# A change to a kernel

A Trainium2 kernel in Tile. Each change is traced through the code before it is run; then its result is given, and at the end why.

## The inputs

From the reference program:

~~~python
D_MODEL = 1024
BATCH = 1
SEQ = 1024
DEPTH = 1
CHUNK = 64
Q_BLOCK = 128
PLE_DIM = 256
D_MIX = D_MODEL
D_ATTN = D_MIX // 2
D_CONV = D_MIX - D_ATTN
N_HEADS_A = 4
HEAD_DIM_V = D_ATTN // N_HEADS_A
HEAD_DIM_QK = HEAD_DIM_V // 2
CONV_WIDTH = 3
N_IN_PARTS = 8
D_IN = 4 * D_ATTN + 4 * D_CONV
EPS = 1e-6
SUBLN_EPS = 1e-5
kernel_name = "hybrid_diffattn_shortconv_chunk_causal"
_drawn_inputs = setup_inputs
def setup_inputs(seed: int = 0) -> dict:
    key = jax.random.key(seed)
    ks = jax.random.split(key, 16)
    f32 = jnp.float32
    x = jax.random.normal(ks[0], (BATCH, SEQ, D_MODEL), f32)
    p = jax.random.normal(ks[1], (DEPTH, BATCH, SEQ, PLE_DIM), f32)
    pre_norm_gain = 1.0 + 0.02 * jax.random.normal(ks[2], (DEPTH, D_MODEL), f32)
    w_in = jax.random.normal(ks[3], (DEPTH, D_MODEL, D_IN), f32) * D_MODEL ** -0.5
    lambda_q1 = 0.1 * jax.random.normal(ks[4], (DEPTH, HEAD_DIM_QK), f32)
    lambda_k1 = 0.1 * jax.random.normal(ks[5], (DEPTH, HEAD_DIM_QK), f32)
    lambda_q2 = 0.1 * jax.random.normal(ks[6], (DEPTH, HEAD_DIM_QK), f32)
    lambda_k2 = 0.1 * jax.random.normal(ks[7], (DEPTH, HEAD_DIM_QK), f32)
    subln_gain = 1.0 + 0.02 * jax.random.normal(ks[8], (DEPTH, HEAD_DIM_V), f32)
    conv_w = jax.random.normal(ks[9], (DEPTH, CONV_WIDTH, D_CONV), f32) * CONV_WIDTH ** -0.5
    w_out = jax.random.normal(ks[10], (DEPTH, D_MIX, D_MODEL), f32) * D_MIX ** -0.5
    post_norm_gain = 1.0 + 0.02 * jax.random.normal(ks[11], (DEPTH, D_MODEL), f32)
    w_ple_proj = jax.random.normal(ks[12], (DEPTH, PLE_DIM, D_MODEL), f32) * PLE_DIM ** -0.5
    ple_norm_gain = 1.0 + 0.02 * jax.random.normal(ks[13], (DEPTH, D_MODEL), f32)
    w_ple_gate = jax.random.normal(ks[14], (DEPTH, D_MODEL, D_MODEL), f32) * D_MODEL ** -0.5
    return {"x": x, "p": p, "pre_norm_gain": pre_norm_gain, "w_in": w_in,
            "lambda_q1": lambda_q1, "lambda_k1": lambda_k1, "lambda_q2": lambda_q2,
            "lambda_k2": lambda_k2, "subln_gain": subln_gain, "conv_w": conv_w,
            "w_out": w_out, "post_norm_gain": post_norm_gain, "w_ple_proj": w_ple_proj,
            "ple_norm_gain": ple_norm_gain, "w_ple_gate": w_ple_gate}
def setup_inputs(seed=0):
    import zlib
    import numpy as np
    out = dict(_drawn_inputs(seed))
    spreads = {}
    factors = {'lambda_k1': 4.078,
     'lambda_q2': 4.304,
     'subln_gain': 19.92,
     'post_norm_gain': 13.525,
     'ple_norm_gain': 27.516}
    for name, (base, spread) in spreads.items():
        noise = np.random.default_rng([zlib.crc32(name.encode()), seed]).standard_normal(out[name].shape)
        drawn = base * np.exp(spread * noise) if base else spread * noise
        out[name] = __import__('jax').numpy.asarray(drawn.astype(out[name].dtype))
    for name, factor in factors.items():
        out[name] = (out[name] * factor).astype(out[name].dtype)
    return out
~~~

## The kernel

This version passes the check below. Parts that the changes do not touch are left out, as marked.

~~~python
from contextlib import ExitStack
import numpy as np
import concourse.bacc as bacc
import concourse.bass as bass
import concourse.tile as tile
from concourse import mybir
from concourse._compat import with_exitstack
from concourse.bass_utils import run_bass_kernel_spmd
from concourse.masks import make_identity
F32 = mybir.dt.float32
F32R = mybir.dt.float32r
AF = mybir.ActivationFunctionType
ALU = mybir.AluOpType
AX = mybir.AxisListType
PSUM = bass.MemoryType.PSUM
DRAM = bass.MemoryType.DRAM
P = 128
S = 1024
D = 1024
NT = S // P
KT = D // P
HALF = 512
H = 4
# ... lines 24 to 49 stand in the diff
        return ps_s.tile([P, HALF], F32, tag="s", bufs=3, name=name)
    def bank_p(name):
        return ps_s.tile([P, HALF], F32, tag="p", bufs=2, name=name)
    def bank_t(name):
        return ps_s.tile([P, HALF], F32, tag="t", bufs=2, name=name)
    ident = const.tile([P, P], F32, name="ident")
    make_identity(nc, ident)
    fold = const.tile([P, P], F32, name="fold")
    own = const.tile([P, 4], F32, name="own")
    nhalf = const.tile([P, 16], F32, name="nhalf")
    G.memset(nhalf, -0.5)
    sm = const.tile([P, 37], F32, name="sm")
    subg = const.tile([P, 1], F32, name="subg")
    rs_e = const.tile([P, 32], F32, name="rs_e")
    def col(base, k):
        return sm[:, base + k:base + k + 1]
    def split(hi, lo, src, scale=None, lo_eng=None):
        if scale is None:
            A.copy(out=hi, in_=src)
            (lo_eng or V).tensor_tensor(out=lo, in0=src, in1=hi.bitcast(F32), op=sub)
        else:
            return (A.activation(out=hi, in_=src, func=AF.Copy, scale=scale),
                    V.scalar_tensor_tensor(out=lo, in0=src, scalar=scale, in1=hi.bitcast(F32), op0=mult, op1=sub))
    def rsqrt(out, ssq, n, eps):
        V.tensor_scalar(out=out, in0=ssq, scalar1=1.0 / n, scalar2=eps, op0=mult, op1=add)
        G.tensor_tensor(out=out, in0=out, in1=nhalf[:, :ssq.shape[-1]], op=ALU.pow)
    def mm3(ps, ah, al, bh, bl, first, last):
        T.matmul(out=ps, lhsT=ah, rhs=bh, start=first, stop=False)
        T.matmul(out=ps, lhsT=ah, rhs=bl, start=False, stop=False)
        T.matmul(out=ps, lhsT=al, rhs=bh, start=False, stop=last)
    def column_sums(acc, pool, extra=None):
        flip = pool.tile([P, HALF], F32, tag="flip", name="flip")
        V.transpose(out=flip, in_=acc)
        part = tiny.tile([P, 32], F32, tag="part", name="part")
        V.tensor_reduce(out=part[:, 0:16], in_=flip.rearrange("p (f r) -> p f r", r=32), axis=AX.X, op=add)
        if extra is not None:
            V.tensor_tensor(out=part[:, 16:32].rearrange("p (t f) -> p t f", t=4),
                            in0=extra.unsqueeze(2).broadcast_to([P, 4, 4]),
                            in1=own.unsqueeze(1).broadcast_to([P, 4, 4]), op=mult)
        n = 16 if extra is None else 32
        ms = bank_t("ms")
        T.matmul(out=ms[:, :n], lhsT=fold, rhs=part[:, :n], start=True, stop=True)
# ... lines 92 to 125 stand in the diff
            nc.sync.dma_start(out=lam_in.rearrange("p a b -> p (a b)"), in_=lams.partition_broadcast(P))
            for m in range(2):
                V.tensor_tensor(out=lam_in[:, 2 * m], in0=lam_in[:, 2 * m], in1=lam_in[:, 2 * m + 1], op=mult)
                V.tensor_reduce(out=lam_e[:, m:m + 1], in_=lam_in[:, 2 * m], axis=AX.X, op=add)
# ... lines 130 to 138 stand in the diff
                s.qs = qk.tile([P, 2, S], F32R, tag="qs", name="qs")
                s.ks = qk.tile([P, 2, 2, S], F32R, tag="ks", name="ks")
                s.bias = qk.tile([P, S], F32, tag="bias", name="bias")
                G.iota(s.bias, pattern=[[-1, S]], base=S - P, channel_multiplier=1, allow_small_or_imprecise_dtypes=True)
                G.tensor_scalar(out=s.bias, in0=s.bias, scalar1=-SLOPES[h], scalar2=None, op0=mult)
                near = s.bias[:, S - P:]
                V.scalar_tensor_tensor(out=near, in0=near, scalar=-1.0, in1=near, op0=mult, op1=ALU.min)
                V.memset(s.bias[0:64, S - 64:S], -SLOPES[h] * BIG)
# ... lines 147 to 184 stand in the diff
                qi = slice(i * P, i * P + P)
                nm = tiny.tile([P, 4], F32, tag="nm", name="nm")
                l = tiny.tile([P, 2], F32, tag="l", name="l")
                first = min(W, HALF) if W - HALF >= 256 or W <= HALF else W - 256
                chunks = [(0, first), (first, W - first)][:1 if W <= HALF else 2]
                low = [3.0e38] * 2
                pr = [ap.tile([P, S], F32, tag=f"p{ii}", name=f"p{ii}"), a2.tile([P, S], F32, tag="p1", name="p1")]
                for ci, (c0, n) in enumerate(chunks):
                    nn = max(256, n)
                    c = slice(c0, c0 + nn)
                    b0 = S - W + c0
                    banks = [bank_s(f"s{m}") for m in range(2)]
                    for m in range(2):
                        for part in range(2):
                            T.matmul(out=banks[m][:, :nn], lhsT=s.qs[:, m, qi], rhs=s.ks[:, m, part, c],
                                     start=part == 0, stop=part == 1)
                    for m in range(2):
                        new = nm[:, 2 * m + ci:2 * m + ci + 1]
                        V.tensor_tensor_reduce(out=pr[m][:, c0:c0 + n], in0=banks[m][:, :n], in1=s.bias[:, b0:b0 + n],
                                               scale=-1.0, scalar=low[m], op0=add, op1=ALU.min, accum_out=new)
                        low[m] = new
                for m in range(2):
                    A.activation(out=pr[m][:, :W], in_=pr[m][:, :W], func=AF.Exp, scale=-1.0, bias=low[m],
                                 accum_out=l[:, m:m + 1])
                if ii == 0:
                    s.r0 = tiny.tile([P, 4], F32, tag="r0", name="r0")
                rl = tiny.tile([P, 1], F32, tag="rl", name="rl")
                V.reciprocal(out=s.r0[:, ii:ii + 1], in_=l[:, 0:1])
                V.reciprocal(out=rl, in_=l[:, 1:2])
                V.scalar_tensor_tensor(out=rl, in0=rl, scalar=l[:, 0:1], in1=nlam, op0=mult, op1=mult)
                V.scalar_tensor_tensor(out=pr[0][:, :W], in0=pr[1][:, :W], scalar=rl, in1=pr[0][:, :W], op0=mult, op1=add)
                s.ws[ii] = pr[0]
            def values(s, g):
                r0 = s.r0
                av = ps_a.tile([P, HALF], F32, tag="a", name="av")
                nj = 4 * g + 4
                for j in range(nj):
                    i0 = max(0, j - 4 * g)
                    tp = bank_t("tpw")
                    for ii in range(i0, 4):
                        T.transpose(out=tp[:, ii * P:(ii + 1) * P], in_=s.ws[ii][:, j * P:(j + 1) * P], identity=ident)
                    wt = a3.tile([P, 2, HALF], F32R, tag="wt", name="wt")
                    c = slice(i0 * P, HALF)
                    split(wt[:, 0, c], wt[:, 1, c], tp[:, c])
                    mm3(av[:, c], s.vs[:, 0, j], s.vs[:, 1, j], wt[:, 0, c], wt[:, 1, c], j == 0, j == nj - 1)
                sq = ap.tile([P, HALF], F32, tag="sq", name="sq")
                A.activation(out=sq, in_=av, func=AF.Square)
                o = mix[s.h][g]
                V.tensor_tensor(out=o, in0=av, in1=o, op=mult)
                ms = column_sums(sq, ap, extra=r0)
                rb = tiny.tile([P, 16], F32, tag="rb", name="rb")
                rs = tiny.tile([P, 16], F32, tag="rs", name="rs")
                V.tensor_copy(out=rb, in_=ms[:, 16:32])
                V.tensor_tensor(out=rs, in0=ms[:, 0:16], in1=rb, op=mult)
                V.tensor_tensor(out=rs, in0=rs, in1=rb, op=mult)
                rsqrt(rs, rs, P, 1e-5)
                V.tensor_tensor(out=rs, in0=rs, in1=rb, op=mult)
                s.rs[g] = rs
            def scale_values(s, g):
                o = mix[s.h][g]
# ... lines 245 to 410 stand in the diff
        c4 = st.enter_context(tc.tile_pool(name="c4", bufs=4, reuse_waits="tile"))
        wp2 = st.enter_context(tc.tile_pool(name="wp2", bufs=5, reuse_waits="tile"))
        order = [(w_out, m) for m in range(KT)] + [(w_gate, m) for m in range(KT)]
        tiles = {}
        def weight(k):
            if k not in tiles:
                src, m = order[k]
                tiles[k] = load_w(src[m], pool=wp if k % KT in (1, 4, 7) else wp2)
            return tiles[k]
        banks = [0]
        def bank():
            banks[0] += 1
            return bank_p("o") if banks[0] % 2 else bank_s("o")
        mT = operand("mT")
        for n in range(2):
            for kt in range(KT):
                split(mT[n][kt][:, 0], mT[n][kt][:, 1], mix[kt][n])
        accs = [None, None]
        def out_half(m, n):
            ps = product(weight(m), mT, n, bank())
            A.copy(out=mix[m][n], in_=ps)
            if m == 0:
                accs[n] = cp.tile([P, HALF], F32, name=f"acc{n}")
                A.activation(out=accs[n], in_=ps, func=AF.Square)
            else:
                sq = c2.tile([P, HALF], F32, tag="sq", name="sqo")
                A.activation(out=sq, in_=ps, func=AF.Square)
                V.tensor_tensor(out=accs[n], in0=accs[n], in1=sq, op=add)
        x1 = None
        def post_stat(n):
            r = tiny.tile([P, 16], F32, tag="rs", name="rso")
            rsqrt(r, column_sums(accs[n], cp)[:, :16], D, 1e-6)
            return r
        def post(n, r):
            S1 = accs[n]
            spread(S1, r)
            for kt in range(KT):
                o = mix[kt][n]
                xt = c4.tile([P, HALF], F32, tag="xt", bufs=3, name="xt")
# ... lines 450 to 454 left out
        def gate_half(m, n):
            if len(re) == n:
                re.append(cp.tile([P, HALF], F32, name=f"re{n}"))
# ... lines 458 to 463 left out
            step = HALF // pieces
            for c0 in range(0, HALF, step):
                c, o = slice(c0, c0 + step), slice(n * HALF + c0, n * HALF + c0 + step)
                ps = bank()[:, :step]
# ... lines 468 to 470 left out
                V.scalar_tensor_tensor(out=e[:, c], in0=t, scalar=1.0, in1=e[:, c], op0=add, op1=mult)
                V.tensor_tensor(out=e[:, c], in0=e[:, c], in1=mix[m][n][:, c], op=add)
                nc.sync.dma_start(out=outT[m * P:(m + 1) * P, o], in_=e[:, c])
        for m in range(KT):
# ... lines 475 to 479 left out
        for m in range(1, KT):
# ... lines 481 to 487 left out
            gate_half(m, 1)
        for m in range(5, 8):
            gate_half(m, 0)
            gate_half(m, 1)
def kernel(x, p, pre_norm_gain, w_in, lambda_q1, lambda_k1, lambda_q2, lambda_k2,
           subln_gain, conv_w, w_out, post_norm_gain, w_ple_proj, ple_norm_gain, w_ple_gate):
    c, a = np.ascontiguousarray, np.asarray
    def columns(g):
        return a(g)[0].reshape(-1, P).T
    def blocks(w):
        w = a(w)[0]
        return c(w.reshape(w.shape[0] // P, P, w.shape[1] // P, P).transpose(2, 1, 0, 3))
    small = np.concatenate([
        columns(pre_norm_gain),
        a(conv_w)[0].reshape(3, 4, P).transpose(2, 1, 0).reshape(P, 12),
        columns(subln_gain),
        columns(post_norm_gain),
# ... lines 505 to 510 stand in the diff
        "small": c(small),
        "lams": c(np.concatenate([a(lambda_q1)[0], a(lambda_k1)[0], a(lambda_q2)[0], a(lambda_k2)[0]])),
        "w_out": blocks(w_out),
        "w_ple": c(blocks(w_ple_proj).transpose(1, 0, 2, 3)),
        "w_gate": blocks(w_ple_gate),
    }
    nc = bacc.Bacc("TRN2", target_bir_lowering=False, num_devices=1, dynamic_dma_scratch_size=1024)
    aps = {n: nc.dram_tensor(f"in_{n}", t.shape, F32, kind="ExternalInput").ap() for n, t in arrays.items()}
    o = nc.dram_tensor("out_0_dram", (D, S), F32, kind="ExternalOutput").ap()
    with tile.TileContext(nc, schedule_with_timeline_sim=True) as tc:
        hybrid_layer(tc, **aps, outT=o)
    r = run_bass_kernel_spmd(nc, [{f"in_{n}": t for n, t in arrays.items()}], core_ids=[0])
    return np.ascontiguousarray(r.results[0]["out_0_dram"].T).reshape(1, S, D)
~~~

## The check

Each version is built for the chip and then run in the instruction-level simulator with its race detector on. The run must end, and the outputs must be finite and agree with the reference within bounds. A version can fail by a data race, a semaphore race, a deadlock, NaN or inf, wrong values, a read of memory that it has not written, or a refusal by the build. The simulator fills memory that was never written with NaN and refuses most reads of bytes that still belong to an earlier tile. Tile gives a tile its slot at its first write; tiles of one tag take their slots in the order in which the code first writes them, while other ready work may be reordered; a deadlock over slots is found when the kernel is built.

## Change 1, to the kernel above

~~~diff
--- before.py
+++ after.py
@@ -24,26 +24,21 @@
 BIG = 1.0e36
 C_PRE, C_CONV, C_SUB, C_POST, C_PLE = 0, 8, 20, 21, 29
 SLOPES = [2.0 ** (-2 * (h + 1)) for h in range(H)]
-PLAN = [
-    ['a0123', 'z', 'v', 'g0', 'a4567', 'g1', 'c1', 'n0', 'c1', 'n1', 'c1'],
-    ['a0123', 'z', 'v', 'g0', 'a4567', 'g1', 'c1', 'n0', 'c1', 'n1', 'c1'],
-    ['a0123', 'z', 'v', 'g0', 'a4567', 'g1', 'c1', 'n0', 'c1', 'n1', 'c1'],
-    ['a0123', 'z', 'v', 'g0', 'a4567', 'g1', 'c1', 'n0', 'c1', 'n1', 'c3', 't2'],
-]
+BLOCK = P * 4
 def half(n):
     return slice(n * HALF, (n + 1) * HALF)
 @with_exitstack
-def hybrid_layer(ctx, tc, xT, pT, w_in, small, lams, w_out, w_ple, w_gate, outT):
+def hybrid_layer(ctx, tc, x, xT, pT, w_in, small, lams, w_out, w_ple, w_gate, outT):
     nc = tc.nc
     V, A, T, G = nc.vector, nc.scalar, nc.tensor, nc.gpsimd
     mult, add, sub = ALU.mult, ALU.add, ALU.subtract
     const = ctx.enter_context(tc.tile_pool(name="const", bufs=1))
     dram = ctx.enter_context(tc.tile_pool(name="dram", bufs=1, space=DRAM))
-    hp = ctx.enter_context(tc.tile_pool(name="hp", bufs=16))
+    hp = ctx.enter_context(tc.tile_pool(name="hp", bufs=1))
     mixp = ctx.enter_context(tc.tile_pool(name="mixp", bufs=1))
     tiny = ctx.enter_context(tc.tile_pool(name="tiny", bufs=3))
     rawp = ctx.enter_context(tc.tile_pool(name="rawp", bufs=3))
-    wp = ctx.enter_context(tc.tile_pool(name="wp", bufs=3))
+    wp = ctx.enter_context(tc.tile_pool(name="wp", bufs=6))
     ps_s = ctx.enter_context(tc.tile_pool(name="ps_s", bufs=3, space=PSUM))
     ps_a = ctx.enter_context(tc.tile_pool(name="ps_a", bufs=1, space=PSUM))
     def bank_s(name):
@@ -92,34 +87,204 @@
         return ms
     def spread(out, row):
         V.transpose(out=out, in_=row.unsqueeze(2).broadcast_to([P, 16, 32]))
-    def load_w(src, pool=None):
+    def half_w(pool=None):
+        return (pool or wp).tile([P, 2, 4, P], F32R, tag="w", name="w")
+    def load_raw(src):
         raw = rawp.tile([P, KT, P], F32, tag="raw", name="raw")
         nc.sync.dma_start(out=raw, in_=src)
-        w = (pool or wp).tile([P, 2, KT, P], F32R, tag="w", name="w")
-        split(w[:, 0], w[:, 1], raw, lo_eng=G)
+        return raw
+    def load_w(src, pool=None):
+        raw = load_raw(src)
+        w = [half_w(pool) for _ in range(2)]
+        for k in range(2):
+            split(w[k][:, 0], w[k][:, 1], raw[:, 4 * k:4 * k + 4], lo_eng=G)
         return w
+    def half_product(bank, w, b, first, last):
+        for j in range(4):
+            mm3(bank, w[:, 0, j], w[:, 1, j], b[j][:, 0], b[j][:, 1], first and j == 0, last and j == 3)
     def product(w, rhs, n, bank):
-        for kt in range(KT):
-            b = rhs[n][kt]
-            mm3(bank, w[:, 0, kt], w[:, 1, kt], b[:, 0], b[:, 1], kt == 0, kt == KT - 1)
+        half_product(bank, w[0], rhs[n][:4], True, False)
+        half_product(bank, w[1], rhs[n][4:], False, True)
         return bank
     def operand(name):
-        return [[hp.tile([P, 2, HALF], F32R, tag="H", name=f"{name}{n}_{kt}") for kt in range(KT)] for n in range(2)]
+        return [[hp.tile([P, 2, HALF], F32R, tag=f"H{n}_{kt}", name=f"{name}{n}_{kt}") for kt in range(KT)] for n in range(2)]
     e_dram = dram.tile([2, KT, P, HALF], F32, name="e_dram")
+    qkv_dram = dram.tile([3, 2, P, 2, HALF], F32, name="qkv_dram")
     def w_in_tile(part, t):
         return load_w(w_in[part * 4 + t])
-    def run(tiles, halves=(0, 1), bank=bank_p):
-        for n in halves:
-            for w, evac in tiles:
-                evac(n, product(w, hT, n, bank("pj")))
     hT = operand("hT")
     mix = [[mixp.tile([P, HALF], F32, tag="mix", bufs=16, name=f"mix{k}_{n}") for n in range(2)] for k in range(KT)]
-    gt = mixp.tile([P, HALF + 2], F32, name="gt")
-    R = [const.tile([P, HALF], F32, name=f"R{n}") for n in range(2)]
+    gt = mixp.tile([P, S + 2], F32, name="gt")
+    R1 = const.tile([P, HALF], F32, name="R1")
+    rs_x = const.tile([P, KT], F32, name="rs_x")
+    def hidden(kt, n, scale):
+        o, h = mix[kt][n], hT[n][kt]
+        V.scalar_tensor_tensor(out=o, in0=o, scalar=col(C_PRE, kt), in1=scale, op0=mult, op1=mult)
+        split(h[:, 0], h[:, 1], o)
+    def load_xT(kt, n):
+        nc.sync.dma_start(out=mix[kt][n], in_=xT[n, kt])
+    def row_scale(n):
+        c = rs_x[:, 4 * n:4 * n + 4]
+        rsqrt(c, c, D, 1e-6)
+        diag = rowp.tile([P, 4, P], F32, tag="t", name="diag")
+        V.tensor_tensor(out=diag, in0=ident.unsqueeze(1).broadcast_to([P, 4, P]),
+                        in1=c.unsqueeze(2).broadcast_to([P, 4, P]), op=mult)
+        r = bank_t("rx")
+        T.matmul(out=r, lhsT=ones, rhs=diag.rearrange("p a b -> p (a b)"), start=True, stop=True)
+        return r
+    def sums(n):
+        for j in range(4):
+            raw = rawp.tile([P, D], F32, tag="raw", name="rawx")
+            nc.sync.dma_start(out=raw, in_=x[4 * n + j])
+            A.activation(out=raw, in_=raw, func=AF.Square, accum_out=rs_x[:, 4 * n + j:4 * n + j + 1])
+    def pair_split(ps, scale=None):
+        w = (two or three).tile([P, 2, HALF], F32R, tag="wt", name="hl")
+        if scale is None:
+            split(w[:, 0], w[:, 1], ps)
+        else:
+            split(w[:, 0], w[:, 1], ps, scale)
+        return w
+    def values_layout(ps, w):
+        vT = rowp.tile([P, HALF], F32, tag="t", name="vT")
+        A.copy(out=vT, in_=ps)
+        tp = bank_t("tpv")
+        for j in range(4):
+            T.transpose(out=tp[:, j * P:(j + 1) * P], in_=vT[:, j * P:(j + 1) * P], identity=ident)
+        split(w[0], w[1], tp.rearrange("p (a b) -> p a b", a=4))
+    rowp = ctx.enter_context(tc.tile_pool(name="rowp", bufs=3))
+    two = three = None
     with ExitStack() as st:
-        qk = st.enter_context(tc.tile_pool(name="qk", bufs=1))
-        rowp = st.enter_context(tc.tile_pool(name="rowp", bufs=3))
-        lam_in = mix[5][1][:, 0:256].rearrange("p (a b) -> p a b", a=4)
+        tp_ = st.enter_context(tc.tile_pool(name="tp", bufs=1))
+        st4 = st.enter_context(ExitStack())
+        s4 = st4.enter_context(tc.tile_pool(name="s4", bufs=2))
+        two = s4
+        ones = tp_.tile([P, P], F32, name="ones")
+        V.memset(ones, 1.0)
+        zero = tp_.tile([P, HALF], mybir.dt.bfloat16, name="zero")
+        V.memset(zero, 0.0)
+        idle = bank_p("idle")
+        for _ in range(22):
+            T.matmul(out=idle, lhsT=zero[:, :P], rhs=zero, start=True, stop=True)
+        for g in range(4):
+            V.tensor_reduce(out=fold[:, 32 * g:32 * g + 32], in_=ident.rearrange("p (a b) -> p b a", a=4), axis=AX.X, op=add)
+        V.tensor_reduce(out=own, in_=ident.rearrange("p (f r) -> p f r", r=32), axis=AX.X, op=add)
+        sums(0)
+        nc.sync.dma_start(out=sm, in_=small)
+        V.tensor_scalar(out=subg, in0=sm[:, C_SUB:C_SUB + 1], scalar1=0.4, scalar2=None, op0=mult)
+        first = []
+        for kt in range(KT):
+            load_xT(kt, 0)
+            if kt in (1, 3, 5):
+                first.append(w_in_tile(kt // 2, 0))
+        R0 = row_scale(0)
+        def project(n, scale, banks):
+            for kt in range(KT):
+                hidden(kt, n, scale)
+                b = hT[n][kt]
+                for w, bank in zip(first, banks):
+                    v = w[kt // 4]
+                    mm3(bank, v[:, 0, kt % 4], v[:, 1, kt % 4], b[:, 0], b[:, 1], kt == 0, kt == KT - 1)
+            for part, (bank, sc) in enumerate(zip(banks, (0.125, None, None))):
+                if part < 2:
+                    w = pair_split(bank, sc)
+                else:
+                    w = two.tile([P, 2, HALF], F32R, tag="wt", name="hlv")
+                    values_layout(bank, [w[:, i].rearrange("p (a b) -> p a b", a=4) for i in range(2)])
+                nc.sync.dma_start(out=qkv_dram[part, n], in_=w.bitcast(F32))
+        project(0, R0, [bank_s("pj") for _ in range(3)])
+        sums(1)
+        for kt in range(KT):
+            load_xT(kt, 1)
+        r = row_scale(1)
+        V.tensor_copy(out=R1, in_=r)
+        project(1, R1, [bank_p("pj"), bank_p("pj"), bank_s("pj")])
+        b11, b12, b21, b22 = hT[0][:4], hT[1][:4], hT[0][4:], hT[1][4:]
+        t1, t2, t3 = [[tp_.tile([P, 2, HALF], F32R, name=f"T{i}_{j}") for j in range(4)] for i in (1, 2, 3)]
+        t4 = [hp.tile([P, 2, HALF], F32R, tag=f"H1_{j}", name=f"T4_{j}") for j in range(4)]
+        for j in range(4):
+            a, b, c, d = mix[j][0], mix[j][1], mix[4 + j][0], mix[4 + j][1]
+            for out, p, q, t in ((a, b, a, t1), (b, d, b, t3), (d, d, a, t2), (c, c, d, t4)):
+                V.tensor_tensor(out=out, in0=p, in1=q, op=sub)
+                split(t[j][:, 0], t[j][:, 1], out)
+        st4.close()
+        sw = st.enter_context(tc.tile_pool(name="sw", bufs=1, reuse_waits="tile"))
+        def weights(ta, tb):
+            ra, rb = load_raw(w_in[ta]), load_raw(w_in[tb])
+            a11, a12, a21, a22 = ra[:, :4], ra[:, 4:], rb[:, :4], rb[:, 4:]
+            s1, s2, s3, s4_ = [sw.tile([P, 4, P], F32, tag="S", bufs=5, name=f"S{i}") for i in range(4)]
+            def operand_of(src, eng):
+                w = half_w()
+                split(w[:, 0], w[:, 1], src, lo_eng=eng)
+                return w
+            w1 = operand_of(a11, G)
+            G.tensor_tensor(out=s1, in0=a21, in1=a22, op=add)
+            V.tensor_tensor(out=s2, in0=s1, in1=a11, op=sub)
+            w6 = operand_of(s2, V)
+            G.tensor_tensor(out=s3, in0=a11, in1=a21, op=sub)
+            w7 = operand_of(s3, G)
+            w5 = operand_of(s1, G)
+            w2 = operand_of(a12, G)
+            w4 = operand_of(a22, G)
+            V.tensor_tensor(out=s4_, in0=a12, in1=s2, op=sub)
+            w3 = operand_of(s4_, V)
+            return w1, w2, w3, w4, w5, w6, w7
+        def pair(ta, tb, o12, o21, o22):
+            w1, w2, w3, w4, w5, w6, w7 = weights(ta, tb)
+            A_, B_, C_, D_ = bank_p("pa"), bank_t("pb"), bank_s("pc"), bank_s("pd")
+            half_product(A_, w1, b11, True, True)
+            p1 = sw.tile([P, HALF], F32, tag="p1", bufs=2, name="p1")
+            A.copy(out=p1, in_=A_)
+            half_product(B_, w6, t2, True, True)
+            u2 = sw.tile([P, HALF], F32, tag="u2", bufs=1, name="u2")
+            V.tensor_tensor(out=u2, in0=B_, in1=p1, op=add)
+            half_product(C_, w7, t3, True, True)
+            V.tensor_tensor(out=p1, in0=C_, in1=u2, op=add)
+            half_product(D_, w5, t1, True, True)
+            V.tensor_tensor(out=o22, in0=D_, in1=p1, op=add)
+            half_product(A_, w2, b21, False, True)
+            half_product(C_, w4, t4, False, True)
+            V.tensor_tensor(out=o21, in0=C_, in1=u2, op=add)
+            half_product(D_, w3, b22, False, True)
+            V.tensor_tensor(out=o12, in0=D_, in1=u2, op=add)
+            return A_
+        def row(name):
+            return rowp.tile([P, HALF], F32, tag="t", name=name)
+        for h in (0, 2):
+            z = [[mix[h + i][n] for n in range(2)] for i in range(2)]
+            z00 = pair(12 + h, 13 + h, z[0][1], z[1][0], z[1][1])
+            for src, dst in ((z00, z[0][0]), (z[1][1], z[1][1]), (z[1][0], z[1][0]), (z[0][1], z[0][1])):
+                t = row("tz")
+                A.activation(out=t, in_=src, func=AF.Tanh, scale=0.5)
+                V.scalar_tensor_tensor(out=dst, in0=t, scalar=1.0, in1=src, op0=add, op1=mult)
+        V.memset(gt[:, 0:2], 0.0)
+        for ct in range(4):
+            o = mix[4 + ct]
+            w = [col(C_CONV, 3 * ct + j) for j in range(3)]
+            c0, c1, u1 = [sw.tile([P, HALF], F32, tag="cu", bufs=4, name=f"cu{i}") for i in range(3)]
+            u0 = pair(24 + ct, 20 + ct, u1, c0, c1)
+            V.tensor_tensor(out=gt[:, 2:2 + HALF], in0=u0, in1=c0, op=mult)
+            V.tensor_tensor(out=gt[:, 2 + HALF:], in0=u1, in1=c1, op=mult)
+            for n in range(2):
+                t = row("tc")
+                g = [gt[:, n * HALF + j:n * HALF + j + HALF] for j in range(3)]
+                A.activation(out=t, in_=g[0], func=AF.Copy, scale=w[0])
+                V.scalar_tensor_tensor(out=t, in0=g[1], scalar=w[1], in1=t, op0=mult, op1=add)
+                V.scalar_tensor_tensor(out=o[n], in0=g[2], scalar=w[2], in1=t, op0=mult, op1=add)
+            bb0, bb1, y1 = [sw.tile([P, HALF], F32, tag="cu", bufs=4, name=f"by{i}") for i in range(3)]
+            y0 = pair(28 + ct, 16 + ct, y1, bb0, bb1)
+            for n, (y, g) in enumerate(((y0, bb0), (y1, bb1))):
+                t = row("ty")
+                A.activation(out=t, in_=y, func=AF.Tanh, scale=0.5)
+                V.scalar_tensor_tensor(out=t, in0=t, scalar=1.0, in1=y, op0=add, op1=mult)
+                V.tensor_tensor(out=o[n], in0=g, in1=o[n], op=mult)
+                V.scalar_tensor_tensor(out=o[n], in0=t, scalar=0.5, in1=o[n], op0=mult, op1=mult)
+    with ExitStack() as st:
+        qk = st.enter_context(tc.tile_pool(name="qk", bufs=1, reuse_waits="tile"))
+        ap = st.enter_context(tc.tile_pool(name="ap", bufs=1, reuse_waits="tile"))
+        a2 = st.enter_context(tc.tile_pool(name="a2", bufs=2, reuse_waits="tile"))
+        a3 = st.enter_context(tc.tile_pool(name="a3", bufs=3, reuse_waits="tile"))
+        two, three = None, a3
+        lam_in = gt[:, 0:256].rearrange("p (a b) -> p a b", a=4)
         lam_e = qk.tile([P, 2], F32, name="lam_e")
         nlam = qk.tile([P, 1], F32, name="nlam")
         def mixing_weight():
@@ -130,9 +295,6 @@
             A.activation(out=lam_e, in_=lam_e, func=AF.Exp)
             V.tensor_tensor(out=nlam, in0=lam_e[:, 1:2], in1=lam_e[:, 0:1], op=sub)
             V.tensor_scalar(out=nlam, in0=nlam, scalar1=-0.2, scalar2=None, op0=add)
-        for g in range(4):
-            V.tensor_reduce(out=fold[:, 32 * g:32 * g + 32], in_=ident.rearrange("p (a b) -> p b a", a=4), axis=AX.X, op=add)
-        V.tensor_reduce(out=own, in_=ident.rearrange("p (f r) -> p f r", r=32), axis=AX.X, op=add)
         class Head:
             def __init__(s, h):
                 s.h = h
@@ -147,38 +309,34 @@
                 s.ws = [None] * 4
                 s.r0 = None
                 s.rs = {}
-            def ev_q(s, n, ps):
+            def place(s, part, n, src):
                 c = half(n)
-                t = rowp.tile([P, HALF], F32, tag="t", name="tq")
-                ql = rowp.tile([P, HALF], F32R, tag="t", name="ql")
-                V.scalar_tensor_tensor(out=t, in0=ps, scalar=0.125, in1=R[n], op0=mult, op1=mult)
                 for m in range(2):
                     r, o = slice(64 * m, 64 * m + 64), slice(64 - 64 * m, 128 - 64 * m)
-                    split(s.qs[r, m, c], ql[r], t[r])
-                    nc.sync.dma_start(out=s.qs[o, m, c].bitcast(F32), in_=ql[r].bitcast(F32))
+                    if part == 0:
+                        nc.sync.dma_start(out=s.qs[r, m, c].bitcast(F32), in_=src[r, 0])
+                        nc.sync.dma_start(out=s.qs[o, m, c].bitcast(F32), in_=src[r, 1])
+                    else:
+                        nc.sync.dma_start(out=s.ks[r, m, :, c].bitcast(F32), in_=src[r])
+                        nc.sync.dma_start(out=s.ks[o, m, :, c].bitcast(F32), in_=src[r])
+            def ev_q(s, n, ps):
+                s.place(0, n, pair_split(ps, 0.125).bitcast(F32))
             def ev_k(s, n, ps):
-                c = half(n)
-                t = rowp.tile([P, HALF], F32, tag="t", name="tk")
-                V.tensor_tensor(out=t, in0=ps, in1=R[n], op=mult)
-                for m in range(2):
-                    r, o = slice(64 * m, 64 * m + 64), slice(64 - 64 * m, 128 - 64 * m)
-                    split(s.ks[r, m, 0, c], s.ks[r, m, 1, c], t[r])
-                    nc.sync.dma_start(out=s.ks[o, m, :, c].bitcast(F32), in_=s.ks[r, m, :, c].bitcast(F32))
+                s.place(1, n, pair_split(ps).bitcast(F32))
+            def new_v(s):
+                s.vs = ap.tile([P, 2, NT, P], F32R, tag="vs", name="vs")
             def ev_v(s, n, ps):
                 if n == 0:
-                    s.vs = ap.tile([P, 2, NT, P], F32R, tag="vs", name="vs")
-                vT = rowp.tile([P, HALF], F32, tag="t", name="vT")
-                V.tensor_tensor(out=vT, in0=ps, in1=R[n], op=mult)
-                tp = bank_t("tpv")
-                for j in range(4):
-                    T.transpose(out=tp[:, j * P:(j + 1) * P], in_=vT[:, j * P:(j + 1) * P], identity=ident)
+                    s.new_v()
                 c = slice(4 * n, 4 * n + 4)
-                split(s.vs[:, 0, c], s.vs[:, 1, c], tp.rearrange("p (a b) -> p a b", a=4))
-            def ev_z(s, n, ps):
-                z, t = mix[s.h][n], rowp.tile([P, HALF], F32, tag="t", name="tz")
-                V.tensor_tensor(out=z, in0=ps, in1=R[n], op=mult)
-                A.activation(out=t, in_=z, func=AF.Tanh, scale=0.5)
-                V.scalar_tensor_tensor(out=z, in0=t, scalar=1.0, in1=z, op0=add, op1=mult)
+                values_layout(ps, (s.vs[:, 0, c], s.vs[:, 1, c]))
+            def recall(s):
+                s.new_v()
+                for n in range(2):
+                    for part in range(2):
+                        s.place(part, n, qkv_dram[part, n])
+                    nc.sync.dma_start(out=s.vs[:, :, 4 * n:4 * n + 4].bitcast(F32),
+                                      in_=qkv_dram[2, n].rearrange("p s (a b) -> p s a b", a=4))
             def softmax(s, i):
                 ii = i % 4
                 W = (i + 1) * P
@@ -245,166 +403,76 @@
                 flip = ap.tile([P, HALF], F32, tag="flip", name="flipa")
                 spread(flip, s.rs[g])
                 V.scalar_tensor_tensor(out=o, in0=flip, scalar=subg, in1=o, op0=mult, op1=mult)
-        with ExitStack() as st0:
-            sp = st0.enter_context(tc.tile_pool(name="sp", bufs=1))
-            s2 = st0.enter_context(tc.tile_pool(name="s2", bufs=2))
-            wph = sp.tile([P, KT, 2, P], F32R, name="wph")
-            wpo = sp.tile([P, KT, 2, P], F32R, name="wpo")
-            splits = {}
-            def load_x(n):
-                for kt in range(KT):
-                    nc.sync.dma_start(out=mix[kt][n], in_=xT[n, kt])
-                    splits[n, kt] = split(hT[n][kt][:, 0], hT[n][kt][:, 1], mix[kt][n], col(C_PRE, kt))
-            def sums_x(n):
-                acc = sp.tile([P, HALF], F32, name=f"accx{n}")
-                hi, lo = splits[n, KT - 1]
-                with tc.issue_after(hi.ins), tc.issue_after(lo.ins):
-                    A.activation(out=acc, in_=mix[0][n], func=AF.Square)
-                    for kt in range(1, KT):
-                        sq = s2.tile([P, HALF], F32, tag="sq", name="sqx")
-                        A.activation(out=sq, in_=mix[kt][n], func=AF.Square)
-                        (G if kt % 3 == 1 else V).tensor_tensor(out=acc, in0=acc, in1=sq, op=add)
-                return acc
-            def row_scale(n, acc):
-                r = tiny.tile([P, 16], F32, tag="rs", name="rsx")
-                rsqrt(r, column_sums(acc, sp)[:, :16], D, 1e-6)
-                spread(R[n], r)
-            def load_ple(c):
-                raw = rawp.tile([P, c.stop - c.start, 2, P], F32, tag="raw", name="rawe")
-                nc.sync.dma_start(out=raw, in_=w_ple[:, c])
-                split(wph[:, c], wpo[:, c], raw)
-            acc_e = [gt[:, :HALF], sp.tile([P, HALF], F32, name="acc_e1")]
-            def embed_scale(n):
-                r = rs_e[:, 16 * n:16 * n + 16]
-                rsqrt(r, column_sums(acc_e[n], sp)[:, :16], D, 1e-6)
-                V.tensor_scalar(out=r, in0=r, scalar1=0.5, scalar2=None, op0=mult)
-            def load_p(n):
-                pth = sp.tile([P, 2, HALF], F32R, tag="pth", name="pth")
-                pto = sp.tile([P, 2, HALF], F32R, tag="pto", name="pto")
-                raw = rawp.tile([P, 2, HALF], F32, tag="raw", name="rawt")
+        acc_e = [gt[:, 0:HALF], gt[:, HALF:S]]
+        ple = []
+        def embed(n):
+            if not ple:
+                for i in range(4):
+                    raw = rawp.tile([P, 4, P], F32, tag="raw", name="rawe")
+                    nc.sync.dma_start(out=raw, in_=w_ple[:, 2 * i:2 * i + 2].rearrange("p m k b -> p (m k) b"))
+                    w = half_w()
+                    split(w[:, 0], w[:, 1], raw, lo_eng=G)
+                    ple.append(w)
+            raw = rawp.tile([P, 2, HALF], F32, tag="raw", name="rawt")
+            nc.sync.dma_start(out=raw, in_=pT[:, n])
+            p = []
+            for k in range(2):
+                w = wp.tile([P, 2, HALF], F32R, tag="w", name="pt")
+                split(w[:, 0], w[:, 1], raw[:, k], lo_eng=G)
+                p.append(w)
+            for m in range(KT):
+                ps = bank_p("ple")
+                w = ple[m // 2]
                 for k in range(2):
-                    nc.sync.dma_start(out=raw[:, k], in_=pT[:, n, k])
-                    split(pth[:, k], pto[:, k], raw[:, k])
-                return pth, pto
-            def embed(n, p):
-                pth, pto = p
-                for m in range(KT):
-                    ps = bank_t("ple") if m % 3 else ps_a.tile([P, HALF], F32, tag="a", name="ple")
-                    for k in range(2):
-                        mm3(ps, wph[:, m, k], wpo[:, m, k], pth[:, k], pto[:, k], k == 0, k == 1)
-                    e = s2.tile([P, HALF], F32, tag="e", bufs=3, name="e")
-                    V.tensor_copy(out=e, in_=ps)
-                    nc.sync.dma_start(out=e_dram[n, m], in_=e)
-                    if m == 0:
-                        A.activation(out=acc_e[n], in_=ps, func=AF.Square)
-                    else:
-                        sq = s2.tile([P, HALF], F32, tag="sqe", name="sqe")
-                        A.activation(out=sq, in_=ps, func=AF.Square)
-                        G.tensor_tensor(out=acc_e[n], in0=acc_e[n], in1=sq, op=add)
-            def hold(f):
-                return lambda n, ps: pend.append((f, n, ps))
-            def flush():
-                for f, n, ps in pend:
-                    f(n, ps)
-                pend.clear()
-            pend = []
-            zero = sp.tile([P, HALF], mybir.dt.bfloat16, name="zero")
-            V.memset(zero, 0.0)
-            idle = bank_p("idle")
-            for _ in range(9):
-                T.matmul(out=idle, lhsT=zero[:, :P], rhs=zero, start=True, stop=True)
-            load_ple(slice(0, 1))
-            pt0 = load_p(0)
-            load_ple(slice(1, 4))
-            nc.sync.dma_start(out=sm, in_=small)
-            V.tensor_scalar(out=subg, in0=sm[:, C_SUB:C_SUB + 1], scalar1=0.4, scalar2=None, op0=mult)
-            wq = w_in_tile(0, 0)
-            load_ple(slice(4, 8))
-            embed(0, pt0)
-            load_x(0)
-            wk = w_in_tile(1, 0)
-            head0 = Head(0)
-            run([(wq, hold(head0.ev_q)), (wk, hold(head0.ev_k))], (0,))
-            pt1 = load_p(1)
-            load_x(1)
-            row_scale(0, sums_x(0))
-            flush()
-            run([(wq, hold(head0.ev_q)), (wk, hold(head0.ev_k))], (1,), bank_s)
-            embed(1, pt1)
-            row_scale(1, sums_x(1))
-            flush()
-            mixing_weight()
-            embed_scale(0)
-            embed_scale(1)
-        ap = st.enter_context(tc.tile_pool(name="ap", bufs=1, reuse_waits="tile"))
-        a2 = st.enter_context(tc.tile_pool(name="a2", bufs=2, reuse_waits="tile"))
-        a3 = st.enter_context(tc.tile_pool(name="a3", bufs=3, reuse_waits="tile"))
-        class Conv:
-            def __init__(s, ct):
-                s.ct, s.kt = ct, 4 + ct
-            def ev_u(s, n, ps):
-                o = mix[s.kt][n]
-                V.tensor_tensor(out=o, in0=ps, in1=R[n], op=mult)
-                G.tensor_tensor(out=o, in0=o, in1=R[n], op=mult)
-            def ev_c(s, n, ps):
-                o = mix[s.kt][n]
-                w = [col(C_CONV, 3 * s.ct + j) for j in range(3)]
-                if n == 0:
-                    V.memset(gt[:, 0:2], 0.0)
+                    i = 2 * (m % 2) + k
+                    mm3(ps, w[:, 0, i], w[:, 1, i], p[k][:, 0], p[k][:, 1], k == 0, k == 1)
+                e = rowp.tile([P, HALF], F32, tag="t", name="e")
+                (V.tensor_copy if m % 2 else A.copy)(out=e, in_=ps)
+                nc.sync.dma_start(out=e_dram[n, m], in_=e)
+                if m == 0:
+                    A.activation(out=acc_e[n], in_=ps, func=AF.Square)
                 else:
-                    V.tensor_copy(out=gt[:, 0:2], in_=gt[:, HALF:HALF + 2])
-                V.tensor_tensor(out=gt[:, 2:2 + HALF], in0=ps, in1=o, op=mult)
-                t = rowp.tile([P, HALF], F32, tag="t", name="tc")
-                V.tensor_scalar(out=t, in0=gt[:, 0:HALF], scalar1=w[0], scalar2=None, op0=mult)
-                V.scalar_tensor_tensor(out=t, in0=gt[:, 1:1 + HALF], scalar=w[1], in1=t, op0=mult, op1=add)
-                V.scalar_tensor_tensor(out=o, in0=gt[:, 2:2 + HALF], scalar=w[2], in1=t, op0=mult, op1=add)
-            def ev_y(s, n, ps):
-                o = mix[s.kt][n]
-                y = rowp.tile([P, HALF], F32, tag="t", name="y")
-                t = rowp.tile([P, HALF], F32, tag="t", name="ty")
-                V.tensor_tensor(out=y, in0=ps, in1=R[n], op=mult)
-                A.activation(out=t, in_=y, func=AF.Tanh, scale=0.5)
-                G.tensor_tensor(out=o, in0=o, in1=R[n], op=mult)
-                V.scalar_tensor_tensor(out=t, in0=t, scalar=1.0, in1=y, op0=add, op1=mult)
-                V.scalar_tensor_tensor(out=o, in0=t, scalar=0.5, in1=o, op0=mult, op1=mult)
-            def ev_b(s, n, ps):
-                o = mix[s.kt][n]
-                V.tensor_tensor(out=o, in0=ps, in1=o, op=mult)
-        convs = [Conv(ct) for ct in range(4)]
-        fill = [(part, cv, ev) for cv in convs for part, ev in ((6, cv.ev_u), (5, cv.ev_c), (7, cv.ev_y), (4, cv.ev_b))]
-        def conv_tiles(k, together=False):
-            todo = [fill.pop(0) for _ in range(k)]
-            if together:
-                run([(w_in_tile(part, cv.ct), ev) for part, cv, ev in todo])
+                    sq = rowp.tile([P, HALF], F32, tag="t", name="sqe")
+                    A.activation(out=sq, in_=ps, func=AF.Square)
+                    G.tensor_tensor(out=acc_e[n], in0=acc_e[n], in1=sq, op=add)
+        def embed_scale(n):
+            r = rs_e[:, 16 * n:16 * n + 16]
+            rsqrt(r, column_sums(acc_e[n], ap)[:, :16], D, 1e-6)
+            V.tensor_scalar(out=r, in0=r, scalar1=0.5, scalar2=None, op0=mult)
+        def run(w, evac, halves=(0, 1)):
+            for n in halves:
+                evac(n, product(w, hT, n, bank_p("pj")))
+        heads = [Head(0)]
+        heads[0].recall()
+        mixing_weight()
+        for j in range(4):
+            hT[1][j] = hp.tile([P, 2, HALF], F32R, tag=f"H1_{j}", name=f"h12_{j}")
+            xt = rowp.tile([P, HALF], F32, tag="t", name="xt")
+            nc.sync.dma_start(out=xt, in_=xT[1, j])
+            V.scalar_tensor_tensor(out=xt, in0=xt, scalar=col(C_PRE, j), in1=R1, op0=mult, op1=mult)
+            split(hT[1][j][:, 0], hT[1][j][:, 1], xt)
+        for h in range(H):
+            hd = heads[h]
+            for i in range(4):
+                hd.softmax(i)
+            if h > 0:
+                run(w_in_tile(2, h), hd.ev_v)
+            hd.values(0)
+            for i in range(4, 8):
+                hd.softmax(i)
+            if h < H - 1:
+                heads.append(Head(h + 1))
+                run(w_in_tile(0, h + 1), heads[-1].ev_q)
+                run(w_in_tile(1, h + 1), heads[-1].ev_k)
+                hd.values(1)
             else:
-                for part, cv, ev in todo:
-                    run([(w_in_tile(part, cv.ct), ev)])
-        for h in range(H):
-            if h > 0:
-                hd = Head(h)
-                run([(w_in_tile(0, h), hd.ev_q), (w_in_tile(1, h), hd.ev_k)])
-            else:
-                hd = head0
-            for step in PLAN[h]:
-                k, v = step[0], step[1:]
-                if k == "a":
-                    for i in v:
-                        hd.softmax(int(i))
-                elif k == "z":
-                    run([(w_in_tile(3, h), hd.ev_z)])
-                elif k == "v":
-                    run([(w_in_tile(2, h), hd.ev_v)])
-                elif k == "g":
-                    hd.values(int(v))
-                elif k == "n":
-                    hd.scale_values(int(v))
-                elif k == "c":
-                    conv_tiles(int(v))
-                elif k == "s":
-                    embed_scale(0)
-                    embed_scale(1)
-                elif k == "t":
-                    conv_tiles(int(v), together=True)
+                embed(0)
+                hd.values(1)
+                embed(1)
+            hd.scale_values(0)
+            hd.scale_values(1)
+        embed_scale(0)
+        embed_scale(1)
     with ExitStack() as st:
         cp = st.enter_context(tc.tile_pool(name="cp", bufs=1, reuse_waits="tile"))
         c2 = st.enter_context(tc.tile_pool(name="c2", bufs=2, reuse_waits="tile"))
@@ -505,6 +573,7 @@
         columns(ple_norm_gain),
     ], axis=1)
     arrays = {
+        "x": c(a(x)[0].reshape(NT, P, D)),
         "xT": c(a(x)[0].T.reshape(KT, P, 2, HALF).transpose(2, 0, 1, 3)),
         "pT": c(a(p)[0, 0].T.reshape(2, P, 2, HALF).transpose(1, 2, 0, 3)),
         "w_in": blocks(w_in),
~~~

### Trace

1. The hunks, in order.
 - PLAN is removed. `x` becomes a kernel argument. `hp` goes from 16 slots of tag `H` to one slot per `H{n}_{kt}`, and `wp` goes from 3 to 6 slots.
 - `load_w` now returns two half tiles `[P, 2, 4, P]` from `half_w`, and `product` runs two `half_product` calls.
 - New DRAM tile `qkv_dram`. `gt` grows to S+2, `R` shrinks to `R1`, and `rs_x` is new.
 - The input phase has `sums`, `row_scale`, `project` and idle matmuls. `t1..t4` and `pair` form seven products per 2x2 block.
 - Heads get `place`, `recall`, `values_layout`. `embed` moves after the heads, with sums in `gt`. `arrays["x"]` is added on the host.
 - The last phase is not in the diff: `wp2` keeps `bufs=5`, and `weight(k)` calls the changed `load_w`.

2. Does the seven-product form give the right sums? Take B11=a, B12=b, B21=c, B22=d. The loop writes a=b-a (T1), b=d-b (T3), d=d-a (T2), c=c-d (B21-T2). On the weight side s1=A21+A22, s2=s1-A11, s3=A11-A21, s4=A12-s2. Then A_=A11·B11+A12·B21 and u2=P1+P6. `o21`=P7+A22(B21-T2)+u2, `o22`=P5+P7+u2, `o12`=P5+S4·B22+u2. These are the four correct blocks.

3. Is the PSUM reuse in `pair` sound? `half_product(A_, w2, b21, False, True)` adds onto a bank already read into `p1`. The PSUM page of the Trainium skill says that a matmul without `first_mm` adds where the bit is set, that `last_mm` has no effect, and that a synchronised mid-group read is allowed. Each bank holds one group, so no other `first_mm` clears it.

4. Do tags collide? `t4` takes `H1_0..3`, the slots of `hT[1][:4]`, whose last readers are in `project(1)`; `pair` reads b11, b21, b22 and T tiles, never b12. `h12_j` later waits for the reads of `t4`, and is rebuilt from xT, gain and R1 before `product` needs it. The slot order closes this.

5. `row_scale`: `diag[p,a,b] = ident[p,b]·c[p,a]`, and the ones matmul puts c of token 128a+b on every partition. `rs_x` column 4n+j is written by the Square accumulation before `rsqrt`. The host reshape `(NT, P, D)` matches `x[4 * n + j]`. `hidden` reads R0 as its only PSUM input, which VectorE allows.

6. Who writes q, k, v for head 0? `project` stores all `[part, n]` for three parts and two halves; `recall` loads them. For m=0, `qs[0:64]` gets hi and `qs[64:128]` gets lo; both partition halves of `ks` get hi and lo. Every byte has a writer.

7. Conv: `pair(24+ct, 20+ct, u1, c0, c1)` gives u then c; `gt[:, 2:514]` and `gt[:, 514:1026]` are filled, and the n=1 taps reach column 1026. In bounds. `lam_in` uses `gt` after that, and `acc_e` takes it after `mixing_weight`.

8. SBUF in the attention phase, by difference: const loses 2048 and gains 32, and `gt` goes from 2056 to 4104 bytes (+2048). `wp` is 6·4096 against 3·8192, equal. Net is about 32 bytes. Padded to 32, the total is 3520 const + 65536 hp + 32768 mix + 4128 gt + 1152 tiny + 12288 raw + 24576 wp + 6144 rowp + 28736 qk + 28672 ap + 8192 a2 + 12288 a3 = 228000. 224 KiB less the 1024 of scratch is 228352, so it fits. The first phase is 150112 + 50688 + 24576 = 225376.

9. Slots of `wp` in `pair`: seven halves against six slots. The seventh, w3, waits for w1, whose only reader is the first product; that product needs only w1, b11 and a free bank, so it can proceed. `embed` holds four `ple` and two `pt` halves, exactly six; `embed(1)` takes the slots released by the first `pt` pair.

10. Slots of the last phase. `load_w(src[m], pool=wp if k % KT in (1, 4, 7) else wp2)` sends three of each eight weights to `wp` and five to `wp2`. Before, one weight was one tile, so 3 + 5 slots held a complete set of eight. Now each is two tiles: `wp` with 6 slots still holds three weights, but `wp2` with 5 slots of half tiles holds two and a half. k=0 takes two, k=2 takes two, k=3 takes one, and the second half of k=3 needs a release.

11. Can that release come? `tiles[k]` is cached, and `weight(m)` is used by `out_half(m, 0)` and `out_half(m, 1)`. The loop bodies are left out. What is printed is `for m in range(KT):`, then `for m in range(1, KT):`, then gates in pairs only for `range(5, 8)`. An n-major order is the natural fit to these headers and to the 3/5 division. In that order k=0 is freed only by `out_half(0, 1)`, traced late.

12. Following n-major order: the second half of k=3 blocks `out_half(3, 0)`, and weights 5 and 6 queue behind it in `wp2`. `out_half(5, 0)` and `out_half(6, 0)` then cannot first-write their banks. `bank()` alternates tags `p` and `s`, so later banks of both tags stay behind them, including the bank of an n=1 product traced after them. That product alone would free k=0: a cycle. If gates 0..4 ran n=0 before n=1, k%8 = 0, 2, 3 would need six halves of five: the same cycle. An m-major order would avoid it.

13. Weighing: arithmetic, layouts and space close. The place that does not close is `wp2`, left at five slots while its tile became half a weight. The forecast is a cycle over slots found at the build, with the left-out loop order as the remaining doubt.

Verdict before the run: it deadlocks (chance of passing: 20 in 100).

### Result

The version deadlocked.

~~~text
DeadlockException: Deadlock detected!
Tile xt_4820 (needed by I-4821, InstDMACopy from kernel.py::518) is waiting for a slot of tag 'xt' (without tag= or offset=, a tile's tag is its name) of pool 'c4' (bufs=3); all of that tag's slots are held by xt_4802, xt_4808, xt_4814.
Tile e_5236 (needed by I-5237, InstDMACopy from kernel.py::528) is waiting for a slot of tag 'e' (without tag= or offset=, a tile's tag is its name) of pool 'c4' (bufs=3); all of that tag's slots are held by e_5064, e_5154, e_5195.
Tile w_4566 (needed by I-4569, InstTensorCopy from kernel.py::63) is waiting for a slot of tag 'w' (without tag= or offset=, a tile's tag is its name) of pool 'wp2' (bufs=5); all of that tag's slots are held by w_4455, w_4456, w_4528, w_4529, w_4565.
Tile raw_4711 (needed by I-4712, InstDMACopy from kernel.py::94) is waiting for a slot of tag 'raw' (without tag= or offset=, a tile's tag is its name) of pool 'rawp' (bufs=3); all of that tag's slots are held by raw_4563, raw_4637, raw_4674.
If the tiles on a line above must be live at the same time, raise bufs= for their tag or give some of them another tag.
  line 589, in kernel: with tile.TileContext(nc, schedule_with_timeline_sim=True) as tc:
~~~

## Trying a fix

Step 10 found this: the five holders in `wp2`, w_4455 to w_4565, are likely both halves of k=0 and k=2 and the first of k=3; w_4566 is its second. A repair can supply ten half slots; `wp` already has its six.

~~~diff
--- before.py
+++ after.py
@@ -478,5 +478,5 @@
         c2 = st.enter_context(tc.tile_pool(name="c2", bufs=2, reuse_waits="tile"))
         c4 = st.enter_context(tc.tile_pool(name="c4", bufs=4, reuse_waits="tile"))
-        wp2 = st.enter_context(tc.tile_pool(name="wp2", bufs=5, reuse_waits="tile"))
+        wp2 = st.enter_context(tc.tile_pool(name="wp2", bufs=10, reuse_waits="tile"))
         order = [(w_out, m) for m in range(KT)] + [(w_gate, m) for m in range(KT)]
         tiles = {}
~~~

Ten half slots restore five whole weights, so with `wp` all eight are held at once as before. The pool takes 40960 bytes, its size before the change. The new risk is space: `rowp` now outlives attention with 6144 bytes. Of about 228,200, 150112 lasting and 40960 here leave about 37,100; the printed `cp`, `c2` and `c4` tiles fit, left-out ones are unknown. Values were never run, but their trace closed. Chance of passing: 80 in 100.

The patched version stopped with an error in the simulator.

~~~text
RuntimeError: I-645: start=False matmul into pa_587 outside an open accumulation group in that PSUM bank (none started, already stopped, or the data belongs to another group): missing start=True?
~~~

### A second try, on top of the first

The first fault is gone: the build passes, and a second fault that it hid now shows. I-645 is a `start=False` matmul into pa_587, the bank `A_` of `pair`. `half_product(A_, w1, b11, True, True)` ends its last matmul with `stop=True`; `half_product(A_, w2, b21, False, True)` then adds without a start. The change wrote both lines, and step 3 accepted the reuse. `C_` and `D_` slip alike after w7 and w5. Dropping the first stops would leave `p1`, `u2` and `o22` reading open groups: hardware permits it, but the simulator's acceptance is unshown. The repair therefore opens a new group for w2, w4 and w3 and carries the first products in SBUF: P1 in `p1`, u2+P7 in `o21`, u2+P5 in `u2`. The return becomes `p1`.

~~~diff
--- before.py
+++ after.py
@@ -239,13 +239,15 @@
             V.tensor_tensor(out=u2, in0=B_, in1=p1, op=add)
             half_product(C_, w7, t3, True, True)
-            V.tensor_tensor(out=p1, in0=C_, in1=u2, op=add)
+            V.tensor_tensor(out=o21, in0=C_, in1=u2, op=add)
             half_product(D_, w5, t1, True, True)
-            V.tensor_tensor(out=o22, in0=D_, in1=p1, op=add)
-            half_product(A_, w2, b21, False, True)
-            half_product(C_, w4, t4, False, True)
-            V.tensor_tensor(out=o21, in0=C_, in1=u2, op=add)
-            half_product(D_, w3, b22, False, True)
+            V.tensor_tensor(out=o22, in0=D_, in1=o21, op=add)
+            V.tensor_tensor(out=u2, in0=D_, in1=u2, op=add)
+            half_product(A_, w2, b21, True, True)
+            V.tensor_tensor(out=p1, in0=A_, in1=p1, op=add)
+            half_product(C_, w4, t4, True, True)
+            V.tensor_tensor(out=o21, in0=C_, in1=o21, op=add)
+            half_product(D_, w3, b22, True, True)
             V.tensor_tensor(out=o12, in0=D_, in1=u2, op=add)
-            return A_
+            return p1
         def row(name):
             return rowp.tile([P, HALF], F32, tag="t", name=name)
~~~

Every product now starts and stops its own group, so no matmul in `pair` adds to a stopped one. The four sums stay P1+P2, u2+P7+P4, u2+P7+P5 and u2+P5+P3. No tile is added; `p1` lives longer in its two slots, and `o21` takes its `cu` slot before `o22`, with four slots for three outputs. What remains is a fault in phases not yet simulated, or rounding against the bounds. Chance of passing: 81 in 100.

The patched version passed the check.

The run confirms both patches together on the check; it was not run on a chip. They cure the faults for the check, giving up the in-bank sums for two more VectorE adds per `pair`. "leave `p1`, `u2` and `o22` reading open groups" is wrong for `u2`, which reads `B_`. The first try's match of holders to weights rests on left-out loops. Dropping the three first stops is untested.

## Why change 1 failed

The rule for the build fault comes from how Tile hands out slots: a tag needs as many slots as tiles that must be live before the first can be released. Before the change one weight was one tile, so `wp2` with five slots held weights 0, 2, 3, 5 and 6 whole.

The run then showed a second fault that the first had hidden. For the matmuls as this kernel writes them, the simulator lets one with `start=False` add only inside a group that is open in that bank, and `stop=True` closes the group. `half_product` with `last` true closes it, so a later call with `first` false has no group to join. The former `product` protected this: one loop over `kt` started on the first and stopped on the last.

This rule is the checker's. By the PSUM page of the Trainium skill `last_mm` clears no bits, so in a version that builds, the late matmul would on a chip add onto the sum in `A_`, `C_` or `D_`. The second patch therefore answers a rule of the check, not a fault that a chip is shown to meet.

On a chip. The build stops while the instructions are being ordered, so no program exists and nothing reaches a chip.

The trace in hindsight. Step 10 decided the build result: "k=0 takes two, k=2 takes two, k=3 takes one, and the second half of k=3 needs a release" fits the five holders and the waiter. The counts hold: in step 8, 6·4096 equals 3·8192, and the five weights that step 10 sends to `wp2` need ten halves.

Step 3 missed the second fault. Its reading of the chip holds, but it asked only what `has_written` does and not whether the check accepts `start=False` after `stop=True`; step 13 carried that gap on with "The place that does not close is `wp2`", which names only one of the two places. Step 1 is imprecise: `embed(0)` and `embed(1)` run inside the last head, around its `values(1)`, and only `embed_scale` follows the heads.

Steps 11 and 12 rested on left-out loop bodies. The message bears out that k=0 was likely still held when k=3 needed its second half. The chain through banks of tags `p` and `s` in step 12 stays a guess, since the message names no bank. Step 2's four block sums agree with the patched version, which forms the same sums partly in SBUF and passed.

To carry over. When a helper starts returning a weight as two tiles in place of one, recount `bufs` of every pool it is called with, in lines outside the diff too, against how many weights must be live before the first is released. When a bank is added to again later, check also that its group was not stopped before.
